# A change to a kernel

A Trainium2 kernel in raw Bass. Each change is traced through the code before it is run; then its result is given, and at the end why.

## The inputs

From the reference program:

~~~python
D_MODEL = 1024
BATCH = 1
SEQ = 512
DEPTH = 2
DEC_BATCH = 8
DEC_SEQ = 1
PAST_LEN = 512
PAGE_SIZE = 128
N_EVEN = (DEPTH + 1) // 2
N_ODD = DEPTH // 2
RMS_EPS = 1e-6
NEG = -1e30
HEAD_DIM = 64
A_HEADS = 8
A_WIDTH = A_HEADS * HEAD_DIM
A_BRANCHES = ((128, 1), (512, 4), (2048, 16))
A_MAX_WINDOW = 2048
A_KEYS = 128
A_BLOCK = 128
POOL_WINDOWS = (2, 4, 8, 16)
POOL_GROUPS = 4
POOL_WIDTH = D_MODEL - A_WIDTH
POOL_GROUP_DIM = POOL_WIDTH // POOL_GROUPS
POOL_HIST = max(POOL_WINDOWS) - 1
EVEN_IN = 3 * A_WIDTH + POOL_WIDTH
EVEN_MIX = A_WIDTH + POOL_WIDTH
GDN_HEADS = 8
GDN_DK = 128
GDN_DV = 128
GDN_QK = GDN_HEADS * GDN_DK
GDN_VW = GDN_HEADS * GDN_DV
GDN_CONV_CH = 2 * GDN_QK + GDN_VW
CONV_WIDTH = 4
GDN_CHUNK = 64
ODD_IN = GDN_CONV_CH + GDN_VW + 2 * GDN_HEADS
FFN_HIDDEN = -(-8 * D_MODEL // (3 * 256)) * 256
kernel_name = 'hybrid_dilated_pool_gdn_decoder_step'
F32 = jnp.float32
~~~

The reference program's inputs, by name, type and shape:

~~~text
x_prompt: float32 [1, 512, 1024]
x_sample: float32 [8, 1, 1024]
state_a_k: float32 [1, 8, 512, 8, 64]
state_a_v: float32 [1, 8, 512, 8, 64]
state_pool: float32 [1, 8, 15, 512]
state_conv: float32 [1, 8, 3, 3072]
state_gdn: float32 [1, 8, 8, 128, 128]
norm_mix: float32 [2, 1024]
norm_ffn: float32 [2, 1024]
w_in_a: float32 [1, 1024, 2048]
w_out_a: float32 [1, 1024, 1024]
w_pool: float32 [1, 4, 128, 128]
pool_scale: float32 [1, 512]
w_in_c: float32 [1, 1024, 4112]
w_conv_c: float32 [1, 4, 3072]
a_log_c: float32 [1, 8]
dt_bias_c: float32 [1, 8]
norm_out_c: float32 [1, 128]
w_out_c: float32 [1, 1024, 1024]
w_ffn_gate: float32 [2, 1024, 2816]
w_ffn_up: float32 [2, 1024, 2816]
w_ffn_down: float32 [2, 2816, 1024]
norm_final: float32 [1024]
~~~

## The kernel

This version passes the check below. Parts that the changes do not touch are left out, as marked.

~~~python
import math
from contextlib import ExitStack
import concourse.bass as bass
import numpy as np
from concourse import mybir
F32 = mybir.dt.float32
F32R = mybir.dt.float32r
ALU = mybir.AluOpType
ACT = mybir.ActivationFunctionType
AX = mybir.AxisListType
P = 128
D_MODEL = 1024
SEQ = 512
NS = 8
T = SEQ + NS
TH = T // 2
KD = D_MODEL // P
HEADS = 8
HD = 64
A_W = HEADS * HD
PAST = 512
POOL_HIST = 15
POOL_WINDOWS = (2, 4, 8, 16)
QB = SEQ // P
# ... lines 25 to 28 left out
CONV = 4
# ... lines 30 to 35 left out
KEYS_B = 96
KEYS = KEYS_A + KEYS_B + 1
# ... lines 38 to 40 left out
N_FFN = 2 * FT + KD * len(PARTS)
# ... lines 42 to 45 left out
N_ALL = N_FFN1 + N_FFN
BLOCK = KD * P
IN_A_TILES = [12, 13, 14, 15, 0, 4, 1, 5, 2, 6, 3, 7, 8, 9, 10, 11]
N_V = 12
C_ID = 0
C_ONE = C_ID + P
C_COL = C_ONE + P
# ... lines 53 to 110 left out
class Steps:
    def __init__(self, sem, names):
        self.sem, self.names, self.n = sem, {x: n for n, x in enumerate(names)}, 0
        assert len(self.names) == len(names)
    def at(self, name, turn=0):
        return turn * len(self.names) + self.names[name] + 1
    def all(self, turn=1):
        return turn * len(self.names)
    def done(self, name, instruction):
        assert self.names[name] == self.n % len(self.names), (name, self.n)
        self.n += 1
        instruction.then_inc(self.sem, 1)
def build(nc, a, o):
    ctx = ExitStack()
    with ctx:
        def sem(name):
            return ctx.enter_context(nc.semaphore(name))
        def sb(name, cols, dt=F32, stack=ctx):
            shape = [P, *cols] if isinstance(cols, (list, tuple)) else [P, cols]
            return stack.enter_context(nc.sbuf_tensor(name, shape, dt))
        NL = len(LEVELS)
        xT = sb("xT", [KD, T])
# ... lines 133 to 135 left out
        rstd = sb("rstd", T)
        ssum = sb("ssum", T)
        sq = sb("sq", [2, T])
        w_raw = sb("w_raw", [2, BLOCK])
        w_hi = sb("w_hi", [2, BLOCK], F32R)
        w_lo = sb("w_lo", [2, BLOCK], F32R)
# ... lines 142 to 147 left out
        g_hi = sb("g_hi", [KD, T], F32R)
        g_lo = sb("g_lo", [KD, T], F32R)
# ... lines 150 to 155 left out
        with ExitStack() as s:
# ... lines 157 to 172 left out
            with ExitStack() as s1:
                bias = sb("bias", SEQ, F32, s1)
# ... lines 175 to 191 left out
        with ExitStack() as s:
# ... lines 193 to 203 left out
            with ExitStack() as s1:
# ... lines 205 to 211 left out
                ab = sb("ab", T, F32, s1)
                abt = sb("abt", [3, T], F32, s1)
            with ExitStack() as s1:
# ... lines 215 to 224 left out
                ceven = ssum[:, 0:QB // 2 * P].rearrange("p (c m) -> p c m", m=P)
# ... lines 226 to 248 left out
                    s_in = sb("s_in", [NS, P], F32, s2)
                    dvexp = sb("dvexp", [2, SEQ], F32R, s2)
                    kv_rows = sb("kv_rows", [2, P], F32R, s2)
        osq, ors = sq[:, 0], sq[:, 1]
        with ExitStack() as s:
# ... lines 254 to 259 stand in the diff
            return acc[:, 2] if b % 2 else aux[:, 2]
        def halves(x):
            return x.rearrange("p (b t) -> p b t", b=2)
        def apart(engine):
            engine.nop()
# ... lines 265 to 275 left out
        def accv(slot):
            return acc[:, 2 * slot:2 * slot + 2, 0:TH]
        def auxv(pair):
            return aux[:, 2 * pair:2 * pair + 2, 0:TH]
# ... lines 280 to 285 left out
        def column(tensor, n):
            return tensor[:, n:n + 1] if isinstance(n, int) else tensor[:, bass.ds(n, 1)]
        w_even, t_odd = (tw[:, r * 2 * P:(r + 1) * 2 * P].rearrange("p (g m) -> p g m", m=P) for r in range(2))
        ident = const[:, C_ID:C_ID + P]
        ones = const[:, C_ONE:C_ONE + P]
        eps_col = const[:, C_COL:C_COL + 1]
# ... lines 292 to 302 left out
        w_hi_made, w_lo_made = sem("w_hi_made"), sem("w_lo_made")
        acc_full = sem("acc_full")
        acc_read = sem("acc_read")
        h_hi_made, h_lo_made, sq_made, ss_added = (sem(n) for n in ("h_hi_made", "h_lo_made", "sq_made", "ss_added"))
        ss_clear, ss_full, ln_made, rstd_made = (sem(n) for n in ("ss_clear", "ss_full", "ln_made", "rstd_made"))
# ... lines 308 to 315 left out
        y_stored = sem("y_stored")
        y_fin_made = sem("y_fin_made")
# ... lines 318 to 393 left out
        at = {e: Steps(sem(f"mix_{e}"), n) for e, n in
              {"pe": pe_att, "dve": dve_att, "act": act_att, "pool": pool_att}.items()}
        pre = {e: Steps(sem(f"pre_{e}"), n) for e, n in {
            "pe": ["chist0", "chist1", "ab", "rows_turned"],
            "act": ["wab_hi", "exp_a", "exp_sp", "ln_sp", "beta"],
            "dve": ["chist0", "chist1", "wab_lo", "prod0", "prod1", "sum1", "prod2", "sum2", "half_r", "ab", "signed", "abs", "sp", "g", "cum",
                    "rows_hi", "beta_lo", "cum_lo", "tokcols", "ncol"],
            "pool": ["wab_zero", "acol_zero", "sign_b", "sign_a", "wab_pad_b0", "wab_pad_a0", "wab_pad_b1", "wab_pad_a1", "rows_zero", "zc", "kv_zero"],
        }.items()}
# ... lines 403 to 407 left out
        }.items()}
# ... lines 409 to 418 left out
        }.items()}
        gb = {e: Steps(sem(f"heads_b_{e}"), n) for e, n in {
            "pe": ["v0", "o0", "s0"] + [f"{x}{c}" for c in range(1, QB) for x in ("ks", "v", "o", "s")] + ["dx", "dqk", "dk_turned", "dv_turned", "outer"],
            "act": [f"v{c}" for c in range(QB)] + ["oT"],
            "dve": ["s0", "r1", "s1", "r2", "s2", "r3", "s3", "dv", "dqk", "do", "d_rows", "dk_lo", "dv_lo", "dvexp", "s_new"],
            "pool": ["s_decayed"],
        }.items()}
# ... lines 426 to 433 stand in the diff
            w = w[k0 * P:(k0 + kt) * P, 0:cols or w.shape[1]]
            return w.rearrange("(k p) (c m) -> c p k m", p=P, m=P)
        block = ctx.enter_context(nc.Block())
        @block.sync
        def _(sp):
            def load(n, slot, src, kt=KD):
                if not isinstance(n, int) or n >= 2:
                    sp.wait_ge(w_lo_made, n - 1)
                sp.dma_start(w_raw[:, slot, 0:kt * P].rearrange("p (k m) -> p k m", m=P), src).then_inc(w_loaded[slot], 16)
# ... lines 443 to 450 left out
            def cached(dst, src, t, signal):
                keys = src[0, :, :, 2 * t:2 * t + 2].rearrange("b t h d -> t b (h d)")
# ... lines 453 to 536 left out
            def tail_turn(it, first, second, third):
# ... lines 538 to 550 left out
                for n, src in third:
                    load(n, n % 2, src)
# ... lines 553 to 560 left out
            with sp.Fori(1, GH // 2 - 1) as i:
# ... lines 562 to 564 left out
            turn(GH - 1, 1, ahead=[src for n, src in gates[:2]])
# ... lines 566 to 569 left out
            for n, src in outs:
                load(n, n % 2, src)
            sp.wait_ge(b_dve.sem, b_dve.at(f"s{QB - 1}", GH - 1))
            sp.dma_start(o["gdn_prompt"][0, 0][GH - 1], state[:]).then_inc(st_stored, 16)
            load(N_OUT_C + 2, 0, out_c[2])
            load(N_OUT_C + 3, 1, out_c[3])
            sp.wait_ge(b_dve.sem, b_dve.at("s_new", GH - 1))
            sp.dma_start(o["gdn_sample"][0].rearrange("b h k v -> h k b v")[GH - 1], s_in[:]).then_inc(s_stored, 16)
            with sp.Fori(2, KD // 2) as i:
# ... lines 579 to 592 stand in the diff
            sp.wait_ge(copied, 16 * (2 * NS + 2))
            sp.wait_ge(s_stored, 16 * GH)
            sp.wait_ge(st_stored, 16 * GH)
            sp.wait_ge(zr_stored, 32 * GH)
        @block.tensor
        def _(pe):
            def product(n, slot, kt, xh, xl, hi_at=None, lo_at=None):
                if not isinstance(n, int) or n >= 2:
                    pe.wait_ge(acc_read, n - 1)
                pe.wait_ge(w_hi_made, n + 1)
                for part, (w, x, ready) in enumerate(((w_hi, xh, hi_at), (w_hi, xl, lo_at), (w_lo, xh, None))):
                    if part == 2:
                        pe.wait_ge(w_lo_made, n + 1)
                    for k in range(kt):
                        if ready:
                            pe.wait_ge(*ready(k))
                        for b in range(2):
                            last = nc.tensor.matmul(acc[:, 2 * slot + b, 0:TH], w[:, slot, k * P:(k + 1) * P],
# ... lines 611 to 616 stand in the diff
                    mm = nc.tensor.matmul(aux[:, b, 0:TH], ones, ssum[:, b * TH:(b + 1) * TH], start=True, stop=True)
                mm.then_inc(ss_full, 1)
            def normed(k):
                return {"hi_at": lambda kt: (h_hi_made, KD * k + kt + 1), "lo_at": lambda kt: (h_lo_made, KD * k + kt + 1)}
            def ffn(k, base, g_base):
                product(base, 0, KD, h_hi, h_lo, **normed(k))
                norm_sum(k)
                product(base + 1, 1, KD, h_hi, h_lo)
                for part, kt in enumerate(PARTS):
                    with pe.Fori(0 if part else 1, kt) as i:
# ... lines 627 to 635 stand in the diff
            pe.wait_ge(const_in, 16)
            pe.wait_ge(par_in, 32)
            nc.tensor.transpose(aux[:, 3, 0:45], par_rows[0:45, 0], ident[0:45, 0:45])
            U.done("par", nc.tensor.transpose(aux[:, 3, 64:64 + 96], par_rows[0:96, 1], ident[0:96, 0:96]))
            pe.wait_ge(xs_in, 16)
            for m in range(KD):
                tr = nc.tensor.transpose(aux[:, 2, m * NS:(m + 1) * NS], xs_tok[0:NS, m * P:(m + 1) * P], ident[0:NS, 0:NS])
            U.done("xs", tr)
            for m in range(KD):
                if m >= 2:
                    pe.wait_ge(up["dve"].sem, up["dve"].at(f"x{m - 2}"))
                for b in range(QB):
                    if m == 0:
                        pe.wait_ge(x_in[b], 16)
                    tr = nc.tensor.transpose(aux[:, m % 2, b * P:(b + 1) * P], x_tok[:, b, m * P:(m + 1) * P], ident)
                U.done(f"x{m}", tr)
            pe.wait_ge(up["dve"].sem, up["dve"].at(f"x{KD - 1}"))
            A, dve_at, act_at = at["pe"], at["dve"], at["act"]
            def turn_v(t):
                pe.wait_ge(acc_read, N_V + t + 1)
                if t:
                    pe.wait_ge(dve_at.sem, dve_at.at("dec_sel0" if t == 1 else f"dec_lo{t - 1}"))
                for b in range(QB):
                    tr = nc.tensor.transpose(acc[:, 3, b * P:(b + 1) * P], zT[:, 8 + t, b * P:(b + 1) * P], ident)
                A.done(f"v_turned{t}", tr)
            def own_rows(name, bank, tile):
                A.done(name, nc.tensor.transpose(bank[0:NS, 0:P], zT[:, tile, SEQ:T], ident))
            def turn_k(t):
                pe.wait_ge(acc_read, 6 + 2 * t)
# ... lines 665 to 673 left out
                for b in range(QB):
                    tr = nc.tensor.transpose(aux[:, 2, b * P:(b + 1) * P], zT[:, 4 + t, b * P:(b + 1) * P], ident)
                A.done(f"k_turned{t}", tr)
            def spread_q(t):
                pe.wait_ge(acc_read, 5 + 2 * t)
                pe.wait_ge(dve_at.sem, dve_at.at(f"pool_lo{t}"))
                for b in range(NS):
                    tr = nc.tensor.transpose(aux[:, b // 4, (b % 4) * P:(b % 4 + 1) * P], zT[:, t, SEQ + b:SEQ + b + 1].to_broadcast([P, P]), ident)
                A.done(f"q_spread{t}", tr)
            def pool_product(g):
                pe.wait_ge(at["pool"].sem, at["pool"].at(f"pool{g}"))
                pe.wait_ge(dve_at.sem, dve_at.at(f"tail_p{g}"))
                if g == 0:
                    pe.wait_ge(pool_in, 32)
                    pe.wait_ge(rstd_made, 1)
                else:
                    pe.wait_ge(dve_at.sem, dve_at.at(f"prod_b{g - 1}"))
                for b in range(2):
                    mm = nc.tensor.matmul(auxv(0)[:, b], wpool[:, g], pooled[:, g % 2, b * TH:(b + 1) * TH], start=True, stop=True)
                A.done(f"pooled{g}", mm)
            for n in range(N_V):
# ... lines 695 to 697 left out
                if n == 2:
                    pe.wait_ge(up["dve"].sem, up["dve"].all())
                    pe.wait_ge(hist_in, 16)
                    for g in range(4):
                        tr = nc.tensor.transpose(aux[:, 3, g * 120:(g + 1) * 120], hist_rows[0:120, g * P:(g + 1) * P], ident[0:120, 0:120])
                    A.done("hist_turned", tr)
                if n == 4:
                    pe.wait_ge(acc_read, 4)
                    for t in range(4):
                        tr = nc.tensor.transpose(aux[0:POOL_HIST + NS, 2, t * P:(t + 1) * P], zT[:, 12 + t, SEQ - POOL_HIST:T], ident)
# ... lines 708 to 714 left out
            def value_sixth(j):
                n = N_IN_A + N_V + j // 6
                if j % 6 == 0:
                    pe.wait_ge(acc_read, n if j else n - 1)
                    pe.wait_ge(w_hi_made, n + 1)
                if j % 6 == 4:
                    pe.wait_ge(w_lo_made, n + 1)
                w, x = ((w_hi, h_hi), (w_hi, h_lo), (w_lo, h_hi))[j % 6 // 2]
                for k in range(4 * (j % 2), 4 * (j % 2) + 4):
                    for b in range(2):
                        last = nc.tensor.matmul(acc[:, b, 0:TH], w[:, n % 2, k * P:(k + 1) * P], x[:, k, b * TH:(b + 1) * TH],
                                                start=j % 6 == 0 and k == 0, stop=j % 6 == 5 and k == KD - 1)
                if j % 6 == 5:
                    last.then_inc(acc_full, 1)
# ... lines 729 to 734 left out
            def out_part(part, heads, m=0):
                w, x = ((w_hi, g_hi), (w_hi, g_lo), (w_lo, g_hi))[part]
                for k in heads:
                    for b in range(2):
                        last = nc.tensor.matmul(acc[:, 2 * m + b, 0:TH], w[:, m, k * P:(k + 1) * P], x[:, k, b * TH:(b + 1) * TH],
# ... lines 740 to 742 left out
            def out_pieces_at(h, b):
                for _ in range(out_early.get((h, b), 0)):
                    j = pieces[0]
                    if j == 0:
                        pe.wait_ge(acc_read, N_OUT_A)
                        pe.wait_ge(w_hi_made, N_OUT_A + 1)
                        pe.wait_ge(dve_at.sem, dve_at.at("pool_lo3"))
                    if j == 2:
                        pe.wait_ge(w_lo_made, N_OUT_A + 1)
# ... lines 752 to 766 left out
            def turn_probs(h, b):
# ... lines 768 to 773 left out
                else:
                    pe.wait_ge(acc_read, N_V)
                if h and h % 2 == 0 and b == 1:
                    pe.wait_ge(dve_at.sem, dve_at.at(f"g_lo{h // 2 - 1}"))
                off = P * b * (b + 1) // 2
                for k in range(b + 1):
                    tr = nc.tensor.transpose(turned_bank(b)[:, k * P:(k + 1) * P], prob[:, h % 2, off + k * P:off + (k + 1) * P], ident)
                A.done(f"p_turned{h}{b}", tr)
            def weigh(h, b):
# ... lines 783 to 788 left out
                for k in range(b + 1):
                    mm = nc.tensor.matmul(aux[:, 3, b * HD:(b + 1) * HD], probT[:, b % 2, k * P:(k + 1) * P],
                                          v_tok[:, k, h * HD:(h + 1) * HD], start=k == 0, stop=k == b)
                A.done(f"pv{h}{b}", mm)
            def samples(h, b):
# ... lines 794 to 801 left out
                if (h, b) == (1, 2):
# ... lines 803 to 806 left out
                    for x in range(4):
                        mm = nc.tensor.matmul(acc[0:64, 3, KEYS - 1:KEYS + 1], dec_self[:, x], ones[:, 0:2], start=x == 0, stop=x == 3)
# ... lines 809 to 813 left out
                if (h, b) in out_at:
# ... lines 815 to 821 left out
                    for c in range(NS):
                        two = slice(c * 64, (c + 1) * 64)
                        nc.tensor.matmul(acc[0:64, 3, 0:P], dec_px[:, 0, two], cv[x % 2][:, c, 0], start=c == 0, stop=False)
                        mm = nc.tensor.matmul(acc[0:64, 3, 0:P], dec_px[0:KEYS_B + 1, 1, two], cv[x % 2][0:KEYS_B + 1, c, 1], start=False, stop=c == NS - 1)
# ... lines 826 to 832 left out
            def turn_out(t, bank):
                pe.wait_ge(dve_at.sem, dve_at.at(f"o{2 * t + 1}"))
                pe.wait_ge(dve_at.sem, dve_at.at(f"pT{2 * t + 1}3"))
                for b in range(QB):
                    tr = nc.tensor.transpose(bank[:, b * P:(b + 1) * P], o_tok[:, b], ident)
# ... lines 838 to 857 left out
            pe.wait_ge(w_hi_made, N_OUT_A + 2)
# ... lines 859 to 865 left out
            for part in range(3):
                last = out_part(part, [3])
            last.then_inc(acc_full, 1)
            pe.wait_ge(w_lo_made, N_OUT_A + 2)
# ... lines 870 to 872 left out
            last.then_inc(acc_full, 1)
# ... lines 874 to 878 left out
            def product_sixth(n, slot, j):
                if j == 0:
                    pe.wait_ge(acc_read, n - 1)
                    pe.wait_ge(w_hi_made, n + 1)
                if j == 4:
                    pe.wait_ge(w_lo_made, n + 1)
# ... lines 885 to 891 left out
                if j == 5:
                    last.then_inc(acc_full, 1)
# ... lines 894 to 904 left out
            for w, x, part in ((wab_hi, h_hi, 0), (wab_hi, h_lo, 1), (wab_lo, h_hi, 2)):
# ... lines 906 to 911 left out
                if part == 1:
                    pe.wait_ge(acc_read, N_IN_C + 1)
# ... lines 914 to 918 left out
            for j in range(6):
# ... lines 920 to 926 left out
                if j == 3:
                    pe.wait_ge(acc_read, N_IN_C + 2)
                    G.done("tail_k", nc.tensor.transpose(acc[0:11, 2, TH:TH + P], zc[:, 1, SEQ:CONV - 1 + T], ident))
            pe.wait_ge(pre["dve"].sem, pre["dve"].at("tokcols"))
            def out_third(m, part, heads):
                if part == 0 and heads[0] == 0:
                    pe.wait_ge(acc_read, N_OUT_C + m - 1)
                    pe.wait_ge(w_hi_made, N_OUT_C + m + 1)
# ... lines 935 to 938 left out
                if part == 2 and heads[0] == 0:
                    pe.wait_ge(w_lo_made, N_OUT_C + m + 1)
# ... lines 941 to 968 left out
            def turn(it, par, g_on, a_on, b_on, c_on):
# ... lines 970 to 985 left out
                def tail_rows(stage, h, name, n, zslot, slot):
                    pe.wait_ge(acc_read, n + 1)
# ... lines 988 to 1035 left out
                def samples(b0):
                    if b_on:
# ... lines 1038 to 1040 left out
                        for b in range(b0, b0 + NS // 2):
                            mm = nc.tensor.matmul(aux[:, 2, 2 * b:2 * b + 2], s_in[:, b], kq[:, b], start=True, stop=True)
# ... lines 1043 to 1144 left out
                if b_on:
# ... lines 1146 to 1148 left out
                    for b in range(2):
                        mm = nc.tensor.matmul(aux[:, 2 + b], kv_rows[0:72, 0], dvexp[0:72, b], start=True, stop=True)
# ... lines 1151 to 1163 left out
            def gb_outer():
                pe.wait_ge(gb["dve"].sem, gb["dve"].at("dvexp", GH - 1))
                for b in range(2):
                    mm = nc.tensor.matmul(aux[:, b], kv_rows[0:72, 0], dvexp[0:72, b], start=True, stop=True)
                B.done("outer", mm)
            def last_turn():
# ... lines 1170 to 1185 left out
                def samples(b0, b1):
# ... lines 1187 to 1189 left out
                    for b in range(b0, b1):
                        mm = nc.tensor.matmul(aux[:, 0, 2 * b:2 * b + 2], s_in[:, b], kq[:, b], start=True, stop=True)
# ... lines 1192 to 1225 left out
                tail_sum(hb, aux[:, 2:4, P:P + TH])
                wait(gb["dve"], "do")
                B.done("dv_turned", nc.tensor.transpose(aux[0:72, 0, 2 * P:3 * P], kv_cols[:, 1, 0:72], ident))
                outs_on(4)
            last_turn()
            for m in range(2):
# ... lines 1232 to 1234 left out
                for part in (0, 2, 1):
                    last = out_third(m, part, [GH - 1])
                last.then_inc(acc_full, 1)
            with pe.Fori(1, KD // 2) as i:
                for s in range(2):
# ... lines 1240 to 1263 stand in the diff
                act.wait_ge(w_loaded[slot], 16 * turn + 16)
                if not isinstance(n, int) or n >= 2:
                    act.wait_ge(acc_full, n - 1)
                nc.scalar.activation(w_hi[:, slot], w_raw[:, slot], ACT.Copy).then_inc(w_hi_made, 1)
# ... lines 1268 to 1280 stand in the diff
                nc.scalar.preload_act_table_set("natural_log_exp_and_others")
                act.wait_ge(ss_full, k + 1)
                nc.scalar.activation(halves(rstd), auxv(0), ACT.Ln, bias=eps_col, scale=1.0 / D_MODEL).then_inc(ln_made, 1)
                act.wait_ge(ln_made, k + 1)
                nc.scalar.activation(rstd[:], rstd[:], ACT.Exp, scale=-0.5).then_inc(rstd_made, 1)
            def ffn(k, base, g_base):
                convert(base + 1, 1, base // 2)
                norm_factor(k)
                nc.scalar.preload_act_table_set("silu_and_others")
                for part, kt in enumerate(PARTS):
                    def gate_up(i, converted=False):
                        n = base + 2 * i
                        if not converted:
                            convert(n + 1, 1, base // 2 + i)
                        act.wait_ge(acc_read, n + 1)
                        nc.scalar.activation(gate_s[:], gate_n[:], ACT.Silu).then_inc(silu_made, 1)
                        convert(n + 2, 0, base // 2 + i + 1)
                        act.wait_ge(gu_made, g_base + i + 1)
                        apart(act)
                        nc.scalar.activation(g_hi[:, i], gu[:], ACT.Copy).then_inc(g_hi_made, 1)
                    if part == 0:
                        gate_up(0, True)
                    with act.Fori(0 if part else 1, kt) as i:
                        gate_up(i)
                    base += 2 * kt
                    g_base += kt
                    def down(i, last):
# ... lines 1308 to 1395 left out
            act.wait_ge(acc_read, N_IN_C + 1)
# ... lines 1397 to 1403 left out
            act.wait_ge(pre_dve.sem, pre_dve.at("sp"))
# ... lines 1405 to 1407 left out
            act.wait_ge(acc_read, N_IN_C + 2)
# ... lines 1409 to 1415 left out
            def gate_silu_on(h):
                act.wait_ge(acc_read, N_GATE + h + 1)
                apart(act)
                nc.scalar.activation(gate_rows(h), gate_rows(h), ACT.Silu).then_inc(gate_silu, 1)
            def gate_hi_on(h):
                act.wait_ge(gate_og, h + 1)
                apart(act)
                nc.scalar.activation(g_hi[:, h], gate_rows(h), ACT.Copy).then_inc(gate_hi, 1)
# ... lines 1424 to 1432 left out
            def turn(it, par, base, g_on, a_on, b_on, c_on):
# ... lines 1434 to 1455 left out
                def last_tap(stage, name, r, h, zslot, n):
                    act.wait_ge(acc_read, n + 1)
                    apart(act)
                    stage.done(f"tap_{name}", nc.scalar.activation(y[:, r], zc[:, zslot, CONV - 1:], ACT.Copy,
                                                                   scale=column(wconv[:, CONV - 1], r * GH + h)))
# ... lines 1461 to 1470 left out
                if a_on:
# ... lines 1472 to 1488 left out
                    for c in (0, 2):
                        A.done(f"du{c}", nc.scalar.activation(decay_u[:, c // 2], decay_u[:, c // 2], ACT.Exp, scale=-1.0,
                                                              bias=tokcols[:, c, bass.ds(64 + ha, 1)]))
# ... lines 1492 to 1601 left out
            nc.scalar.preload_act_table_set("natural_log_exp_and_others")
            act.wait_ge(gb["pe"].sem, gb["pe"].at(f"o{QB - 1}", GH - 1))
            B.done("oT", nc.scalar.activation(yo[:, 1, 0:SEQ], aux[:, 3], ACT.Copy))
            tail_sq(GH - 1, 1)
            convert(N_OUT_C + 1, 1, N_OUT_C // 2)
            tail_factor(GH - 1, aux[:, 2:4, P:P + TH])
            gate_hi_on(7)
            def out(i):
                for s in range(2):
                    n = N_OUT_C + 2 * i + s
                    if s or not isinstance(i, int):
                        convert(n + 1, 1 - s, N_OUT_C // 2 + i + s)
                    norm_tile(3, 2 * i + s, s, acc_read, n + 1)
            out(0)
            with act.Fori(1, KD // 2) as i:
# ... lines 1617 to 1636 stand in the diff
                dve.wait_ge(w_hi_made, n + 1)
                nc.vector.tensor_tensor(w_lo[:, slot], w_raw[:, slot], w_hi[:, slot].bitcast(F32), ALU.subtract).then_inc(w_lo_made, 1)
            def norm_tile(k, m, x_sem=None, x_at=None):
                if k == 4:
                    return
                dve.wait_ge(h_hi_made, KD * k + m + 1)
# ... lines 1643 to 1650 stand in the diff
            def ffn(k, base, g_base):
                convert(base + 1, 1)
                dve.wait_ge(rstd_made, k + 1)
                for part, kt in enumerate(PARTS):
                    def gate_up(i, converted=False):
                        n, g = base + 2 * i, g_base + i
# ... lines 1657 to 1662 left out
                        dve.wait_ge(acc_read, n + 2)
                        nc.vector.tensor_tensor(gu[:], up_n[:], gate_s[:], ALU.mult).then_inc(gu_made, 1)
                        dve.wait_ge(g_hi_made, g + 1)
                        nc.vector.tensor_tensor(g_lo[:, i], gu[:], g_hi[:, i].bitcast(F32), ALU.subtract).then_inc(g_lo_made, 1)
                    if part == 0:
                        gate_up(0, True)
                    with dve.Fori(0 if part else 1, kt) as i:
                        gate_up(i)
                    base += 2 * kt
                    g_base += kt
                    with dve.Fori(0, KD // 2 - 1) as i:
                        for s in range(2):
                            convert(base + 2 * i + s + 1, 1 - s)
                            add_to_stream(base + 2 * i + s, 2 * i + s, s)
                            if part == 2:
# ... lines 1678 to 1700 left out
            dve.wait_ge(rstd_made, 1)
# ... lines 1702 to 1712 left out
            def score_samples(t):
# ... lines 1714 to 1717 left out
                for x in range(2):
                    if t:
                        dve.wait_ge(A.sem, A.at(f"sum_{'ab'[x]}{t - 1}"))
                    A.done(f"prod_{'ab'[x]}{t}", nc.vector.tensor_tensor(prod[0:ext[x], x].rearrange("p (b m) -> p b m", m=P), spread[0:ext[x]],
                                                                        ck[t % 2][0:ext[x], :, x], ALU.mult))
                for x in range(2):
                    dve.wait_ge(A.sem, A.at(f"prod_{'ab'[x]}{t}"))
                    A.done(f"sum_{'ab'[x]}{t}", nc.vector.tensor_reduce(
                        dec_s[0:ext[x], x].rearrange("p (b h) -> p b h", h=HEADS)[:, :, 2 * t:2 * t + 2],
                        prod[0:ext[x], x].rearrange("p (b r d) -> p b r d", b=NS, d=HD), AX.X, ALU.add))
# ... lines 1728 to 1811 left out
            def head_lo(t, bank):
                dve.wait_ge(act_at.sem, act_at.at(f"g_hi{t}"))
                A.done(f"g_lo{t}", nc.vector.tensor_tensor(g_lo[:, t, 0:SEQ], bank, g_hi[:, t, 0:SEQ].bitcast(F32), ALU.subtract))
            dve.wait_ge(tab_in, 16)
            for h in range(HEADS + 1):
                if h < HEADS:
# ... lines 1818 to 1820 left out
                    dve.wait_ge(A.sem, A.at(f"bias{h}"))
# ... lines 1822 to 1889 left out
            dve.wait_ge(rstd_made, 3)
# ... lines 1891 to 1897 left out
            R.done("ab", nc.vector.tensor_tensor(halves(ab), aux[:, 2:4, 0:TH], halves(rstd), ALU.mult))
# ... lines 1899 to 1907 left out
            R.done("sp", nc.vector.scalar_tensor_tensor(abt[0:104, 2], abt[0:104, 0], 0.0, abt[0:104, 1], ALU.max, ALU.add))
# ... lines 1909 to 1930 left out
            def gate_raw_on(h):
                dve.wait_ge(acc_full, N_GATE + h + 1)
                nc.vector.tensor_tensor(halves(gate_rows(h)), accv(h % 2), halves(rstd), ALU.mult).then_inc(acc_read, 1)
# ... lines 1934 to 1937 left out
            def gate_lo_on(h):
                dve.wait_ge(gate_hi, h + 1)
                nc.vector.tensor_tensor(g_lo[:, h], gate_rows(h), g_hi[:, h].bitcast(F32), ALU.subtract).then_inc(gate_lo, 1)
# ... lines 1941 to 2206 left out
            B.done("dvexp", nc.vector.tensor_tensor(dvexp[0:72].rearrange("p a (c m) -> p (a c) m", m=P), kv_rows[0:72, 1].bitcast(F32).unsqueeze(1).to_broadcast([72, NS, P]),
                                                    delta[0:72, G_SEL:G_SEL + GH].unsqueeze(2).to_broadcast([72, NS, P]), ALU.mult))
            def new_samples():
                own(gb["pe"], "outer", GH - 1)
                own(gb["pool"], "s_decayed", GH - 1)
                B.done("s_new", nc.vector.tensor_tensor(s_in[:].rearrange("p b m -> p (b m)"), s_in[:].rearrange("p b m -> p (b m)"),
                                                        aux[:, 0:2].rearrange("p a t -> p (a t)"), ALU.add))
            def out(i):
                for s in range(2):
                    if s or not isinstance(i, int):
                        convert(N_OUT_C + 2 * i + s + 1, 1 - s)
                    add_to_stream(N_OUT_C + 2 * i + s, 2 * i + s, s)
                    norm_tile(3, 2 * i + s)
            out(0)
            new_samples()
            with dve.Fori(1, KD // 2) as i:
# ... lines 2223 to 2234 stand in the diff
                if k:
# ... lines 2236 to 2251 stand in the diff
            pool.wait_ge(up["pe"].sem, up["pe"].all())
            pool.dma_start(cnt[:], a["pool_table"].rearrange("p (g t) -> p g t", g=4)).then_inc(pool_in, 16)
            pool.dma_start(wpool[:], a["w_pool"][0].rearrange("g c d -> c g d")).then_inc(pool_in, 16)
            pool.dma_start(hist_rows[0:120], a["state_pool"][0].rearrange("b j c -> (b j) c")).then_inc(hist_in, 16)
            pool.dma_start(dec_tab[0:64], a["decode_table"]).then_inc(dec_in, 16)
# ... lines 2257 to 2261 left out
            for g in range(4):
                pool.wait_ge(acc_read, g + 1)
                src = zT[:, 12 + g]
                for n in range(g + 1):
                    dst, s = run[:, n % 2], 1 << n
                    A.done(f"run{g}{n}a", nc.gpsimd.tensor_tensor(dst[:, s:SEQ], src[:, s:SEQ], src[:, 0:SEQ - s], ALU.add))
                    A.done(f"run{g}{n}b", nc.gpsimd.tensor_copy(dst[:, 0:s], src[:, 0:s]))
                    pool.wait_ge(A.sem, A.at(f"run{g}{n}b"))
                    src = dst
                mean = run[:, (g + 1) % 2]
                A.done(f"mean{g}", nc.gpsimd.tensor_tensor(mean[:, 0:SEQ], src[:, 0:SEQ], cnt[:, g, 0:SEQ], ALU.mult))
# ... lines 2273 to 2291 left out
            pool.wait_ge(acc_full, N_OUT_A + 1)
# ... lines 2293 to 2314 left out
            pool.wait_ge(acc_read, N_IN_C)
# ... lines 2316 to 2384 left out
~~~

## The check

Each version is built for the chip and then run in the instruction-level simulator with its race detector on. The run must end, and the outputs must be finite and agree with the reference within bounds. A version can fail by a data race, a semaphore race, a deadlock, NaN or inf, wrong values, a read of memory that it has not written, or a refusal by the build. The simulator fills memory that was never written with NaN and refuses most reads of bytes that still belong to an earlier tile.

## Change 1, to the kernel above

~~~diff
--- before.py
+++ after.py
@@ -254,6 +254,7 @@
             y_fin = sb("y_fin", [KD, T], F32, s)
             y_tok = sb("y_tok", [QB + 1, D_MODEL], F32, s)
             r_tok = sb("r_tok", 2 * (QB + 1), F32, s)
+            s_tok = sb("s_tok", [2, KD * NS], F32, s)
         acc = ctx.enter_context(nc.psum_tensor("acc", [P, 4, 512], F32))
         aux = ctx.enter_context(nc.psum_tensor("aux", [P, 4, 512], F32))
         def turned_bank(b):
@@ -426,8 +427,9 @@
         gt = {e: Steps(sem(f"heads_t_{e}"), n) for e, n in {"pe": ["osum"], "act": ["o_sq", "o_ln", "o_rs"], "dve": ["on"]}.items()}
         gate_silu, gate_og, gate_hi, gate_lo = (sem(f"gate_{n}") for n in ("silu", "og", "hi", "lo"))
         fin = {e: Steps(sem(f"fin_{e}"), n) for e, n in {
-            "pe": ["y0", "y1", "y2", "sums", "y3", "y4"], "act": ["ln", "ln_s", "rstd", "rstd_s", "y_tok1", "y_tok3"],
-            "dve": ["y_tok0", "y_tok2", "y_tok4"]}.items()}
+            "pe": ["half", "sums", "ys", "y0", "y1", "y2", "y3_high", "y3_low"],
+            "act": ["ln", "rstd", "ys", "y1", "y2_low", "y3_high"],
+            "dve": ["add_a", "sq_a", "ss_a", "sq_b", "ss_b", "ss_s", "y_s", "y0", "y2_high", "y3_low"]}.items()}
         w_in_a, w_out_a = a["w_in_a"][0], a["w_out_a"][0]
         w_in_c, w_out_c = a["w_in_c"][0], a["w_out_c"][0]
         def column_blocks(w, k0=0, kt=KD, cols=None):
@@ -579,14 +581,19 @@
                 for s in range(2):
                     load(N_OUT_C + 2 * i + s, s, out_c[2 * i + s])
             ffn(1, N_FFN1)
-            for b in range(QB + 1):
-                copier = fin["act" if b in (1, 3) else "dve"]
-                sp.wait_ge(copier.sem, copier.at(f"y_tok{b}"))
-                if b < QB:
-                    sp.dma_start(o["y_prompt"][0, b * P:(b + 1) * P, :], y_tok[:, b]).then_inc(y_stored, 16)
-                else:
-                    sp.dma_start(o["y_sample"].rearrange("b t d -> (b t) d"), y_tok[0:NS, b]).then_inc(y_stored, 16)
-            sp.wait_ge(y_stored, 16 * (QB + 1))
+            def store(engine, name, b, cols):
+                sp.wait_ge(fin[engine].sem, fin[engine].at(name))
+                sp.dma_start(o["y_prompt"][0, b * P:(b + 1) * P, cols], y_tok[:, b, cols]).then_inc(y_stored, 16)
+            whole, low, high = slice(0, D_MODEL), slice(0, D_MODEL // 2), slice(D_MODEL // 2, D_MODEL)
+            sp.wait_ge(fin["act"].sem, fin["act"].at("ys"))
+            sp.dma_start(o["y_sample"].rearrange("b t (m p) -> (b t m) p", p=P), y_tok[0:KD * NS, QB, 0:P]).then_inc(y_stored, 16)
+            store("dve", "y0", 0, whole)
+            store("act", "y1", 1, whole)
+            store("act", "y2_low", 2, low)
+            store("dve", "y2_high", 2, high)
+            store("act", "y3_high", 3, high)
+            store("dve", "y3_low", 3, low)
+            sp.wait_ge(y_stored, 16 * (QB + 3))
             sp.wait_ge(stored, 16 * 5)
             for q in range(2):
                 sp.wait_ge(k_stored[q], 32)
@@ -611,6 +618,19 @@
                                                     x[:, k, b * TH:(b + 1) * TH], start=part == 0 and k == 0,
                                                     stop=part == 2 and k == kt - 1)
                 last.then_inc(acc_full, 1)
+            def product_by_halves(n, slot, kt, xh, xl):
+                pe.wait_ge(acc_read, n - 1)
+                pe.wait_ge(w_hi_made, n + 1)
+                pe.wait_ge(w_lo_made, n + 1)
+                for b in range(2):
+                    for part, (w, x) in enumerate(((w_hi, xh), (w_hi, xl), (w_lo, xh))):
+                        for k in range(kt):
+                            last = nc.tensor.matmul(acc[:, 2 * slot + b, 0:TH], w[:, slot, k * P:(k + 1) * P],
+                                                    x[:, k, b * TH:(b + 1) * TH], start=part == 0 and k == 0,
+                                                    stop=part == 2 and k == kt - 1)
+                    if b == 0:
+                        fin["pe"].done("half", last)
+                last.then_inc(acc_full, 1)
             def norm_sum(k):
                 pe.wait_ge(ss_added, KD * (k + 1))
                 for b in range(2):
@@ -627,9 +647,13 @@
                         product(base + 2 * i, 0, KD, h_hi, h_lo)
                         product(base + 2 * i + 1, 1, KD, h_hi, h_lo)
                     base += 2 * kt
-                    with pe.Fori(0, KD // 2) as i:
+                    final = base + KD == N_ALL
+                    with pe.Fori(0, KD // 2 - 1 if final else KD // 2) as i:
                         product(base + 2 * i, 0, kt, g_hi, g_lo, lambda j: (g_hi_made, g_base + j + 1), lambda j: (g_lo_made, g_base + j + 1))
                         product(base + 2 * i + 1, 1, kt, g_hi, g_lo)
+                    if final:
+                        product(N_ALL - 2, 0, kt, g_hi, g_lo)
+                        product_by_halves(N_ALL - 1, 1, kt, g_hi, g_lo)
                     base += KD
                     g_base += kt
             U = up["pe"]
@@ -1240,24 +1264,34 @@
                     product(N_OUT_C + 2 * i + s, s, KD, g_hi, g_lo)
             ffn(3, N_FFN1, FT)
             Z, fd, fa = fin["pe"], fin["dve"], fin["act"]
-            banks = [acc[:, 0:2], acc[:, 2:4], aux[:, 0:2], acc[:, 0:2], acc[:, 2:4]]
-            pe.wait_ge(y_fin_made, KD)
+            banks = [aux[:, 0:2], aux[:, 2:4], acc[:, 0:2], acc[:, 2:4]]
+            def turn_y(b, tiles):
+                for m in tiles:
+                    tr = nc.tensor.transpose(banks[b][:, m // 4, (m % 4) * P:(m % 4 + 1) * P], y_fin[:, m, b * P:(b + 1) * P], ident)
+                return tr
+            def token_sums(chunks):
+                for c in chunks:
+                    mm = nc.tensor.matmul(acc[:, 2, 2 * c:2 * c + 2], ssum[:, c * P:(c + 1) * P], ones[:, 0:2], start=True, stop=True)
+                return mm
+            pe.wait_ge(fd.sem, fd.at("ss_a"))
+            token_sums(range(2))
+            pe.wait_ge(rstd_made, 4)
+            pe.wait_ge(y_fin_made, KD - 1)
+            turn_y(0, range(KD - 1))
+            turn_y(1, range(4))
+            pe.wait_ge(fd.sem, fd.at("ss_b"))
+            token_sums(range(2, QB))
+            pe.wait_ge(fd.sem, fd.at("ss_s"))
+            Z.done("sums", nc.tensor.matmul(acc[0:KD * NS, 2, 2 * QB:2 * QB + 2], s_tok[:, 0], ones[:, 0:2], start=True, stop=True))
+            pe.wait_ge(fd.sem, fd.at("y_s"))
+            Z.done("ys", nc.tensor.transpose(acc[0:KD * NS, 2, P:2 * P], s_tok[:, 1], ident))
+            Z.done("y0", turn_y(0, [KD - 1]))
+            Z.done("y1", turn_y(1, range(4, KD)))
             pe.wait_ge(acc_read, N_ALL)
-            pe.wait_ge(rstd_made, 4)
-            for b in range(QB + 1):
-                rows_b = P if b < QB else NS
-                if b == 3:
-                    pe.wait_ge(ss_added, KD * 5)
-                    for c in range(QB + 1):
-                        rows_c = P if c < QB else NS
-                        mm = nc.tensor.matmul(aux[0:rows_c, 2, 2 * c:2 * c + 2], ssum[:, c * P:c * P + rows_c], ones[:, 0:2], start=True, stop=True)
-                    Z.done("sums", mm)
-                    pe.wait_ge(fd.sem, fd.at("y_tok0"))
-                if b == 4:
-                    pe.wait_ge(fa.sem, fa.at("y_tok1"))
-                for m in range(KD):
-                    tr = nc.tensor.transpose(banks[b][0:rows_b, m // 4, (m % 4) * P:(m % 4 + 1) * P], y_fin[:, m, b * P:b * P + rows_b], ident)
-                Z.done(f"y{b}", tr)
+            Z.done("y2", turn_y(2, range(KD)))
+            Z.done("y3_high", turn_y(3, range(4, KD)))
+            pe.wait_ge(fa.sem, fa.at("ys"))
+            Z.done("y3_low", turn_y(3, range(4)))
         @block.scalar
         def _(act):
             def convert(n, slot, turn):
@@ -1268,13 +1302,17 @@
             def gamma(k, m):
                 return column(par, KD * NORM_ROWS[k] + m)
             def norm_tile(k, m, slot, x_sem, x_at):
-                if k or not isinstance(m, int) or m >= 2:
+                final = k == 4 and isinstance(m, int) and m == KD - 1
+                if final:
+                    nc.scalar.preload_act_table_set("natural_log_exp_and_others")
+                elif k or not isinstance(m, int) or m >= 2:
                     act.wait_ge(ss_added, KD * k + m - 1)
                 act.wait_ge(x_sem, x_at)
                 apart(act)
                 if k < 4:
                     nc.scalar.activation(h_hi[:, m], xT[:, m], ACT.Copy, scale=gamma(k, m)).then_inc(h_hi_made, 1)
-                nc.scalar.activation(sq[:, slot], xT[:, m], ACT.Square).then_inc(sq_made, 1)
+                if not final:
+                    nc.scalar.activation(sq[:, slot], xT[:, m], ACT.Square).then_inc(sq_made, 1)
                 if k == 4:
                     nc.scalar.activation(y_fin[:, m], xT[:, m], ACT.Copy, scale=gamma(k, m)).then_inc(y_fin_made, 1)
             def norm_factor(k):
@@ -1617,20 +1655,20 @@
                 out(i)
             ffn(3, N_FFN1, FT)
             Z, zp = fin["act"], fin["pe"]
-            nc.scalar.preload_act_table_set("natural_log_exp_and_others")
+            def keep_y(name, done, rows_b, b, src, cols):
+                act.wait_ge(zp.sem, zp.at(done))
+                Z.done(name, nc.scalar.activation(y_tok[0:rows_b, b, cols], src, ACT.Copy, scale=r_tok[0:rows_b, 2 * b:2 * b + 1]))
             act.wait_ge(zp.sem, zp.at("sums"))
-            for name, fn, src_t, kw in (("ln", ACT.Ln, aux[:, 2], dict(bias=eps_col, scale=1.0 / D_MODEL)), ("rstd", ACT.Exp, r_tok, dict(scale=-0.5))):
-                if name == "rstd":
-                    act.wait_ge(Z.sem, Z.at("ln_s"))
-                Z.done(name, nc.scalar.activation(r_tok[:, 0:2 * QB], src_t[:, 0:2 * QB], fn, **kw))
-                if name == "ln":
-                    kw = dict(bias=eps_col[0:NS], scale=1.0 / D_MODEL)
-                Z.done(name + "_s", nc.scalar.activation(r_tok[0:NS, 2 * QB:2 * QB + 2], src_t[0:NS, 2 * QB:2 * QB + 2], fn, **kw))
-            act.wait_ge(Z.sem, Z.at("rstd_s"))
-            for b in (1, 3):
-                act.wait_ge(zp.sem, zp.at(f"y{b}"))
-                Z.done(f"y_tok{b}", nc.scalar.activation(y_tok[:, b], (acc[:, 2:4] if b == 1 else acc[:, 0:2]).rearrange("p a t -> p (a t)"),
-                                                         ACT.Copy, scale=r_tok[:, 2 * b:2 * b + 1]))
+            nc.scalar.activation(r_tok[:, 0:2 * QB], acc[:, 2, 0:2 * QB], ACT.Ln, bias=eps_col, scale=1.0 / D_MODEL)
+            Z.done("ln", nc.scalar.activation(r_tok[0:KD * NS, 2 * QB:2 * QB + 2], acc[0:KD * NS, 2, 2 * QB:2 * QB + 2], ACT.Ln,
+                                              bias=eps_col[0:KD * NS], scale=1.0 / D_MODEL))
+            act.wait_ge(Z.sem, Z.at("ln"))
+            Z.done("rstd", nc.scalar.activation(r_tok[:], r_tok[:], ACT.Exp, scale=-0.5))
+            act.wait_ge(Z.sem, Z.at("rstd"))
+            keep_y("ys", "ys", KD * NS, QB, acc[0:KD * NS, 2, P:2 * P], slice(0, P))
+            keep_y("y1", "y1", P, 1, aux[:, 2:4].rearrange("p a t -> p (a t)"), slice(0, D_MODEL))
+            keep_y("y2_low", "y2", P, 2, acc[:, 0], slice(0, D_MODEL // 2))
+            keep_y("y3_high", "y3_high", P, 3, acc[:, 3], slice(D_MODEL // 2, D_MODEL))
         @block.vector
         def _(dve):
             def convert(n, slot):
@@ -1643,8 +1681,31 @@
                 nc.vector.scalar_tensor_tensor(h_lo[:, m], xT[:, m], column(par, KD * NORM_ROWS[k] + m), h_hi[:, m].bitcast(F32),
                                                ALU.mult, ALU.subtract).then_inc(h_lo_made, 1)
             def add_to_stream(n, m, slot):
+                if isinstance(n, int) and n == N_ALL - 1:
+                    add_last(m, slot)
+                    return
                 dve.wait_ge(acc_full, n + 1)
                 nc.vector.tensor_tensor(halves(xT[:, m]), accv(slot), halves(xT[:, m]), ALU.add).then_inc(acc_read, 1)
+            def add_last(m, slot):
+                Z, half = fin["dve"], (slice(0, TH), slice(TH, T))
+                def squares(x, waits):
+                    for at in waits:
+                        dve.wait_ge(*at)
+                    Z.done(f"sq_{'ab'[x]}", nc.vector.tensor_tensor(sq[:, 1, half[x]], xT[:, m, half[x]], xT[:, m, half[x]], ALU.mult))
+                    dve.wait_ge(Z.sem, Z.at(f"sq_{'ab'[x]}"))
+                    dve.wait_ge(ss_added, KD * 5 - 1)
+                    Z.done(f"ss_{'ab'[x]}", nc.vector.tensor_tensor(ssum[:, half[x]], ssum[:, half[x]], sq[:, 1, half[x]], ALU.add))
+                dve.wait_ge(fin["pe"].sem, fin["pe"].at("half"))
+                Z.done("add_a", nc.vector.tensor_tensor(xT[:, m, half[0]], acc[:, 2 * slot, 0:TH], xT[:, m, half[0]], ALU.add))
+                squares(0, [(Z.sem, Z.at("add_a")), (ss_added, KD * 5 - 2)])
+                dve.wait_ge(acc_full, N_ALL)
+                nc.vector.tensor_tensor(xT[:, m, half[1]], acc[:, 2 * slot + 1, 0:TH], xT[:, m, half[1]], ALU.add).then_inc(acc_read, 1)
+                squares(1, [(acc_read, N_ALL)])
+                turned = [x.rearrange("p (t m) -> p t m", m=KD) for x in (s_tok[:, 0], s_tok[:, 1])]
+                dve.wait_ge(Z.sem, Z.at("ss_b"))
+                Z.done("ss_s", nc.vector.tensor_copy(turned[0], ssum[:, SEQ:T].unsqueeze(2).to_broadcast([P, NS, KD])))
+                dve.wait_ge(y_fin_made, KD)
+                Z.done("y_s", nc.vector.tensor_copy(turned[1], y_fin[:, :, SEQ:T].rearrange("p m t -> p t m")))
             def scaled(out, n, slot):
                 dve.wait_ge(acc_full, n + 1)
                 nc.vector.tensor_tensor(halves(out), accv(slot), halves(rstd), ALU.mult).then_inc(acc_read, 1)
@@ -2223,12 +2284,12 @@
                 out(i)
             ffn(3, N_FFN1, FT)
             Z, zp, za = fin["dve"], fin["pe"], fin["act"]
-            dve.wait_ge(za.sem, za.at("rstd_s"))
-            for b, bank in ((0, acc[:, 0:2]), (2, aux[:, 0:2]), (4, acc[:, 2:4])):
-                rows_b = P if b < QB else NS
-                dve.wait_ge(zp.sem, zp.at(f"y{b}"))
-                Z.done(f"y_tok{b}", nc.vector.tensor_scalar(y_tok[0:rows_b, b], bank[0:rows_b].rearrange("p a t -> p (a t)"),
-                                                            r_tok[0:rows_b, 2 * b:2 * b + 1], None, ALU.mult))
+            dve.wait_ge(za.sem, za.at("rstd"))
+            for name, done, b, src, cols in (("y0", "y0", 0, aux[:, 0:2].rearrange("p a t -> p (a t)"), slice(0, D_MODEL)),
+                                             ("y2_high", "y2", 2, acc[:, 1], slice(D_MODEL // 2, D_MODEL)),
+                                             ("y3_low", "y3_low", 3, acc[:, 2], slice(0, D_MODEL // 2))):
+                dve.wait_ge(zp.sem, zp.at(done))
+                Z.done(name, nc.vector.tensor_scalar(y_tok[:, b, cols], src, r_tok[:, 2 * b:2 * b + 1], None, ALU.mult))
         @block.gpsimd
         def _(pool):
             def add_squares(k):
@@ -2236,16 +2297,17 @@
                     pool.wait_ge(ss_full, k)
                 nc.gpsimd.memset(ssum[:], 0.0).then_inc(ss_clear, 1)
                 pool.wait_ge(ss_clear, k + 1)
-                def add(i):
-                    for s in range(2):
+                def add(i, slots=2):
+                    for s in range(slots):
                         before = KD * k + 2 * i + s
                         pool.wait_ge(sq_made, before + 1)
-                        if k or s or not isinstance(i, int):
+                        if k or s or not isinstance(i, int) or i:
                             pool.wait_ge(ss_added, before)
                         nc.gpsimd.tensor_tensor(ssum[:], ssum[:], sq[:, s], ALU.add).then_inc(ss_added, 1)
                 add(0)
-                with pool.Fori(1, KD // 2) as i:
+                with pool.Fori(1, KD // 2 - 1) as i:
                     add(i)
+                add(KD // 2 - 1, 1 if k == 4 else 2)
             add_squares(0)
             A, up_dve, pe_at, dve_at, act_at = at["pool"], up["dve"], at["pe"], at["dve"], at["act"]
             pool.wait_ge(up_dve.sem, up_dve.all())
~~~

### Trace

1. The hunks in order.
 - `s_tok` [2, 64] F32 is added (512 bytes per partition).
 - The `fin` step lists are rewritten.
 - SP stores: seven DMAs, waiting on `y_stored` at 16*7.
 - PE gets `product_by_halves`, writing acc banks 2 and 3, and `final` splits the last down loop.
 - PE tail: token sums and the sample transpose go to acc bank 2; y0 to aux 0-1, y1 to aux 2-3, y2 to acc 0-1, y3 to acc 2-3.
 - ACT `norm_tile` drops the Square on the last tile and preloads tables. The ACT tail has Ln, Exp and four copies.
 - DVE gets `add_last` and a new tail.
 - Pool `add_squares(4)` does seven adds.

2. Do the step names match the code order?
 - PE calls `half, sums, ys, y0, y1, y2, y3_high, y3_low`, equal to the list.
 - ACT calls `ln, rstd, ys, y1, y2_low, y3_high`, equal.
 - DVE calls add_a, sq_a, ss_a, sq_b, ss_b, ss_s, y_s, y0, y2_high, y3_low, equal.
 - No assertion fires.

3. Stores: one sample store, y0, y1, and two each for rows 2 and 3 make 7. QB+3 = 7, so the wait needs 112. The rearranged sample rows are b*8+m, 64 of them, from `y_tok[0:64, QB, 0:P]`. The counts agree.

4. PE down loop. `final` holds where base + 8 == N_ALL, which is the last part only.
 - Fori 0..2 covers N_ALL-8 to N_ALL-3, then N_ALL-2 in slot 0 and N_ALL-1 in slot 1.
 - `product_by_halves` waits `acc_read` N_ALL-2, so tile N_ALL-3, the previous slot 1 user, has been read.
 - The g waits were met at trip 0. Each half starts its own bank with `start` at part 0, k 0. This closes.

5. Pool counts for k = 4.
 - `add(0)` gives 33 and 34, Fori(1,3) gives 35 to 38, and `add(3, 1)` gives 39 = KD*5-1.
 - `sq_made` ends at 39, and the m=6 add waits for 39.
 - For k = 0, `add(3)` is a Python int, but `or i` keeps its `ss_added` wait.
 - For k = 0..3 the total stays 8 per round. No hang arises here.

6. Can DVE overwrite `sq[:, 1]` early? The last Pool reader of slot 1 is m=5, signalled by 38. `squares(0, ...)` waits KD*5-2 = 38. The ssum additions wait for 39, so Pool's m=6 add is complete. Each square is waited through `sq_a` or `sq_b`. The second add is waited through `acc_read` N_ALL.

7. DVE `add_a` reads acc bank 2 after `half`, while PE writes bank 3 for half 1. The banks differ. The second add reads bank 3 after `acc_full` N_ALL. Meanwhile `token_sums(range(2))` writes bank 2 after `ss_a`, which follows `add_a`. Chunks 0 and 1 read ssum 0:256, inside the finished 0:260. Bank 2 is free and the source is ready.

8. ACT on the last tile waits `acc_read` N_ALL. DVE had already waited for `add_a`, so both halves of `xT[:, 7]` are written. It then makes `y_fin_made` 8. The ACT `down` lines and the last DVE trip are left out; the printed int tests need m = 7 and n = N_ALL-1 as Python ints there.

9. Sources of the transposes.
 - `turn_y(0, range(7))` waits `y_fin_made` 7 and `rstd_made` 4, the latter freeing aux 0-1 from the Ln of norm 3.
 - Tile 7 is used only after `y_s`, which follows DVE's wait for `y_fin_made` 8.
 - `ss_s` fills columns t*8+m with ssum[t], and `y_s` fills t*8+m with y_fin[m, t], so row t*8+m has the matching sum and agrees with the store.
 - `token_sums(range(2, QB))` waits `ss_b`; chunk 2 takes 256:260 from `ss_a`. Values are consistent.

10. Tail banks, one pair at a time.
 - PE writes y1 in aux 2-3 while DVE y0 reads aux 0-1: different banks.
 - y2 in acc 0-1 follows `acc_read` N_ALL.
 - ACT reads bank 0 and DVE bank 1 for y2.
 - y3_high writes bank 3 and y3_low bank 2. The latter waits `fa.at("ys")`, after ACT has finished both Ln reads and the ys copy of bank 2.

11. Is the earlier write to bank 2 guarded too? PE runs `Z.done("sums", ...)` and then `pe.wait_ge(fd.sem, fd.at("y_s"))` and `Z.done("ys", nc.tensor.transpose(acc[0:KD * NS, 2, P:2 * P], ...))`. After `sums`, value 2 of the PE step semaphore, ACT starts `activation(r_tok[:, 0:2 * QB], acc[:, 2, 0:2 * QB], ACT.Ln, ...)` and a second Ln on `acc[0:64, 2, 8:10]`. Both read bank 2, partitions 0-63 included, columns 0-9. The transpose writes bank 2, partitions 0-63, columns 128-255.

12. Could `y_s` imply that Ln is complete? DVE's `y_s` waits `ss_b`, then `y_fin_made` 8. ACT's y_fin copy stands before its wait for `sums` and before Ln, so it says nothing about Ln. `ss_s` itself waits only for DVE's own `ss_b`. The PE has no wait on `fa.at("ln")`; its first wait on ACT steps is for `ys`, after this transpose. So the Ln reads and the ys write are unordered.

13. Do disjoint columns excuse it? The Trainium skill's PSUM page says TensorE writing and ScalarE reading one bank × quadrant collide even at different addresses, and that guarding goes by bank × quadrant. Quadrants 0 and 1 are shared. The timing is close: `y_s` is one small DVE copy after `ss_s`, and `sums` waits on `ss_s`, so the transpose can be issued as ACT begins Ln. The old code put sums in aux bank 2 and then no transpose there.

14. Remaining: `r_tok` is 2*5 = 10 wide. The Exp reads `r_tok[:]` on all 128 partitions, yet Ln writes columns 8:10 on partitions 0-63 only. Partitions 64-127 of those columns have no printed write under this name. Can NaN enter an output? The copies for `ys` use rows 0-63 only, but the Exp itself reads bytes that were never written, or old bytes of another tensor at that address.

15. Ranking. Step 14 is a read of `r_tok[64:128, 8:10]` with no producer, certain on every schedule, since Exp covers the full tile. The old code read only 0:NS of these columns in its `rstd_s` step, and split Exp for that reason. Step 12 is an unordered bank pair, possible or probable by timing. Both come in the ACT tail: the bank pair is opened by Ln, and Exp follows. The certain fault ranks first: the forecast is that the check meets the read of unwritten rows, with the bank 2 conflict as the rival.

Verdict before the run: it reads memory that it has not written, or goes out of bounds (chance of passing: 4 in 100).

### Result

The version failed with a data race.

~~~text
PsumBankConflict: PSUM bank conflict (core 0): Activation READ(acc) and the earlier PE WRITE(acc) both use PSUM bank 2, partitions 0-31, and nothing orders them: the earlier instruction is PE instruction #10723 and engine Activation is only synchronized with PE instructions through #10722.
Prior Instruction I-7461 :  PE Matmult wait:S[fin_dve]>=7 out=[dt.float32@acc_set+1152:[[2048, 64], [1, 128]]] in=[dt.float32@const_set:[[261, 128], [1, 128]], dt.float32@s_tok_set+64:[[128, 128], [1, 64]]] start_tensor_calc=True stop_tensor_calc=True is_transpose=True tile_size=(128, 64) tile_position=(0, 0)  update:S[fin_pe]++1
Current Instruction I-9810 : ACT Activation wait:S[fin_pe]>=2 out=[dt.float32@r_tok_set:[[10, 128], [1, 8]]] in=[dt.float32@acc_set+1024:[[2048, 128], [1, 8]], dt.float32@const_set+256:[[261, 128], [1, 1]], 0.0009765625, 0] func=ActivationFunctionType.Ln 
~~~

## Trying a fix

Steps 11 to 13 found it: PE #10723, the `ys` transpose waiting only `fin_dve` 7, against ACT Ln waiting `fin_pe` 2, in bank 2. PE must wait for `ln`, which covers both reads. Step 14's Exp over unwritten `r_tok` rows is mended too, by splitting it like Ln.

~~~diff
--- before.py
+++ after.py
@@ -1285,4 +1285,5 @@
             Z.done("sums", nc.tensor.matmul(acc[0:KD * NS, 2, 2 * QB:2 * QB + 2], s_tok[:, 0], ones[:, 0:2], start=True, stop=True))
             pe.wait_ge(fd.sem, fd.at("y_s"))
+            pe.wait_ge(fa.sem, fa.at("ln"))
             Z.done("ys", nc.tensor.transpose(acc[0:KD * NS, 2, P:2 * P], s_tok[:, 1], ident))
             Z.done("y0", turn_y(0, [KD - 1]))
@@ -1664,5 +1665,6 @@
                                               bias=eps_col[0:KD * NS], scale=1.0 / D_MODEL))
             act.wait_ge(Z.sem, Z.at("ln"))
-            Z.done("rstd", nc.scalar.activation(r_tok[:], r_tok[:], ACT.Exp, scale=-0.5))
+            nc.scalar.activation(r_tok[:, 0:2 * QB], r_tok[:, 0:2 * QB], ACT.Exp, scale=-0.5)
+            Z.done("rstd", nc.scalar.activation(r_tok[0:KD * NS, 2 * QB:2 * QB + 2], r_tok[0:KD * NS, 2 * QB:2 * QB + 2], ACT.Exp, scale=-0.5))
             act.wait_ge(Z.sem, Z.at("rstd"))
             keep_y("ys", "ys", KD * NS, QB, acc[0:KD * NS, 2, P:2 * P], slice(0, P))
~~~

The transpose now starts after both Ln reads, and Ln needs only `sums`, which PE issues earlier, so no cycle arises. Each Exp covers exactly what its Ln wrote, and the step counts stay the same. The first Ln and first Exp carry no increment and rely on the engine's queue order. The left-out `down` lines and the placement of `s_tok` over older tiles are the remaining risks; a pass is likelier than not. Chance of passing: 82 in 100.

The patched version passed the check.

The patched version passed, which bears out the missing order; it was not run on a chip. The wait on `fa.at("ln")` cures the race. No run tested the split Exp alone. The patch gives up the overlap of the `ys` transpose with Ln, and holds back the `y0` and `y1` transposes queued behind it. Putting that transpose after them, with the `fin` list reordered, would be another place for the wait.

## Why change 1 failed

The deciding rule is order by bank × quadrant: a TensorE write and a ScalarE read there need a wait between them even at disjoint columns. It is in the message and in the Trainium skill's PSUM page. Before the change `sums` went to aux bank 2, and the transposes after it, y3 and y4, went to acc banks 0-1 and 2-3.

By the same page, an overlap on a chip raises a collision error and can give Ln wrong data. Whether the two overlap in time on a chip is not run.

The trace in hindsight. Step 15 ranked the reported race below step 14's read of `r_tok[64:128, 8:10]`, which it called "certain on every schedule", and step 13 treated the race partly as a matter of timing.

The printed order shows otherwise. Exp waits for `Z.at("ln")`, and Ln itself is one side of the unordered pair. The checker objects to a missing order between the two accesses, so no close timing is needed, and the pair is met at Ln, before Exp.

Step 14's fact holds in the code: `Exp` covers `r_tok[:]`, while Ln wrote columns 8:10 only on partitions 0-63. The failing run stopped earlier, so whether the check would refuse that read was not run. The patched version lacks it: each Exp covers only what an Ln wrote.

To carry over. When a small result is put in a PSUM bank that another engine is about to read, look for waits, direct or through another engine, that put the read before each later write by a different engine in the same bank and quadrant, whatever the columns. Rank an unordered pair by where its accesses stand in the program, not by how likely they are to overlap.
